# A change to a kernel

A Trainium2 kernel in raw Bass. Each change is traced through the code before it is run; then its result is given, and at the end why.

## The inputs

From the reference program:

~~~python
D_MODEL = 1024
BATCH = 1
SEQ = 256
DEPTH = 2
N_MIXERS = 2
N_LAYERS_A = (DEPTH + 1) // 2
N_LAYERS_B = DEPTH // 2
A_HEADS = 4
A_QK_DIM = D_MODEL // (2 * A_HEADS)
A_V_DIM = D_MODEL // A_HEADS
A_CHUNK = 128
A_HQ = A_HEADS * A_QK_DIM
A_HV = A_HEADS * A_V_DIM
A_IN_COLS = 2 * A_HQ + 2 * A_HV + 2 * A_HEADS
B_HEADS = 8
B_HEAD_DIM = D_MODEL // (2 * B_HEADS)
B_V_DIM = 2 * B_HEAD_DIM
B_ROT_DIM = B_HEAD_DIM // 4
ROPE_THETA = 500000.0
Q_BLOCK = 128
B_IN_COLS = 3 * D_MODEL
N_EXPERTS = 16
N_GROUPS = 4
EXPERTS_PER_GROUP = N_EXPERTS // N_GROUPS
TOP_K = 2
D_EXPERT = 512
MOE_BLOCK = 128
EPS = 1e-6
RW_HEADS = 8
RW_HEAD = 64
RW_DIM = RW_HEADS * RW_HEAD
RW_LORA_W = 64
RW_LORA_A = 64
RW_LORA_G = 128
RW_SPLITS = [RW_DIM, 2 * RW_DIM, 3 * RW_DIM, 3 * RW_DIM + RW_LORA_W,
             3 * RW_DIM + RW_LORA_W + RW_LORA_A]
SG_GROUPS = 4
SG_CHUNK = 128
SG_GROUP_DIM = 128
SG_DIM = SG_GROUPS * SG_GROUP_DIM
AB_IN_DIM = AB_SHIFT_DIM + 2 * SG_DIM
MLA_HEADS = 16
def setup_inputs(seed=0):
    out = dict(first_inputs(seed))
    for name, value in second_inputs(seed + 1).items():
        if name != "x":
            out[name + "_2"] = value
    return out
def setup_inputs(seed=0):
    import zlib
    import numpy as np
    out = dict(_drawn_inputs(seed))
    spreads = {}
    factors = {'a_h_norm': 3.146,
     'b_q_norm': 5.425,
     'b_k_norm': 7.773,
     'b_lam_k1': 2.699,
     'b_lam_k2': 3.351,
     'b_o_norm': 3.678,
     'rw_w2_2': 8.0,
     'rw_a0_2': 2.877,
     'rw_k_k_2': 8.0,
     'rw_k_a_2': 4.887,
     'rw_gn_g_2': 8.0,
     'rw_gn_b_2': 7.707,
     'sg_ln_g_2': 8.0,
     'sg_ln_b_2': 8.0,
     'sg_b_2': 2.749,
     'mla_q_norm_2': 8.0,
     'mla_kv_norm_2': 8.0,
     'moe_b_group_2': 8.0,
     'moe_b_expert_2': 8.0}
    for name, (base, spread) in spreads.items():
        noise = np.random.default_rng([zlib.crc32(name.encode()), seed]).standard_normal(out[name].shape)
        drawn = base * np.exp(spread * noise) if base else spread * noise
        out[name] = jnp.asarray(drawn.astype(out[name].dtype))
    for name, factor in factors.items():
        out[name] = (out[name] * factor).astype(out[name].dtype)
    return out
~~~

## The kernel

This version passes the check below. Parts that the changes do not touch are left out, as marked.

~~~python
from contextlib import ExitStack, contextmanager
import math
import numpy as np
import concourse.bass as bass
from concourse import mybir
F32 = mybir.dt.float32
I32 = mybir.dt.int32
ALU = mybir.AluOpType
ACT = mybir.ActivationFunctionType
AX_X = mybir.AxisListType.X
P = 128
D = 1024
KT = D // P
S = 256
TT = S // P
RING = 6
SLOT = 4096
BUF = 2048
# ... lines 19 to 28 left out
EPS_COL, LN_EPS_COL, GN_EPS_COL, ONE_COL, WARM_COL = 26, 27, 28, 29, 30
# ... lines 30 to 32 left out
MAXLEFT = 14
# ... lines 34 to 76 left out
    names, at, parts = {}, 0, []
# ... lines 78 to 108 left out
def stage(nc, tag, names):
    names = names.split()
    with ExitStack() as held:
        sems = [held.enter_context(nc.semaphore(f"{tag}_{n}", num=STAGE_SEM0 + i)) for i, n in enumerate(names)]
        with nc.Block() as block:
            yield (block, *sems)
        nc.all_engine_barrier(sems_to_clear=range(STAGE_SEM0, STAGE_SEM0 + len(names)))
# ... lines 116 to 133 left out
class Chip:
    def __init__(self, nc, t, ctx, cnames):
        self.nc, self.t = nc, t
        def sb(name, shape, dt=F32):
            return ctx.enter_context(nc.sbuf_tensor(name, shape, dt))
        self.ring = sb("ring", [P, RING, SLOT])
        self.X = sb("X", [P, KT, S])
        self.H = sb("H", [P, KT, S])
        self.big = sb("scratch", [P, NBUF * BUF])
        self.B = [self.big[:, i * BUF:(i + 1) * BUF] for i in range(NBUF)]
        self.PS = ctx.enter_context(nc.psum_tensor("PS", [P, 8, BANK], F32))
# ... lines 145 to 161 left out
        self.plan = []
        self.used = 0
# ... lines 164 to 169 left out
        at, _ = VCOL[name]
        return self.vec[:, at + j:at + j + w]
    def const(self, name):
        at, w = self.cnames[name]
        return self.consts[:, at:at + w]
    def row(self, name, j=0, w=None):
        at, ww = RCOL[name]
        w = ww if w is None else w
        return self.t["rows"][0:1, at + j:at + j + w].to_broadcast([P, w])
    def unit(self, u):
        _, a, b = self.plan[u].shape
        return self.ring[:, u % RING, 0:a * b].rearrange("p (a b) -> p a b", b=b)
    def loaded(self, eng, u):
        eng.wait_ge(self.slot_loaded[u % RING], 16 * (u // RING + 1))
    def freed(self, u):
        return self.slot_free[u % RING]
# ... lines 186 to 192 left out
        x, at = self.spare_plan[self.spare_used][i]
        _, a, b = x.shape
# ... lines 195 to 199 left out
    def catch_up(self, sp, most=RING):
# ... lines 201 to 203 left out
    def refill(self, sp, u0, n):
        for u in range(u0, u0 + n):
            self.load(sp, u + RING)
def w_units(w, widths=None):
    k, n = w.shape
    v = w.rearrange("(k p) n -> p k n", p=P)
    out, at = [], 0
    widths = widths or [min(SLOT // (k // P), n)] * (n // min(SLOT // (k // P), n))
    for b in widths:
        out.append(v[:, :, at:at + b])
        at += b
    assert at == n
    return out
def project(C, tag, tiles, units, evict, on="act", nb=4, loads=(), late={}, late_evict=None,
            vector=None, vector_end=None, scalar_at={}, tensor_at={}, tensor_end=None, vector_at={}):
    nc = C.nc
    u0 = C.used
    last_of = {}
    for i, (u, _, _, _) in enumerate(tiles):
        if u is not None:
            last_of[u] = i
    with stage(nc, tag, "chain summed evicted late_evicted aside reply landed") as (
            block, chain, summed, evicted, late_evicted, aside, reply, landed):
        @block.sync
        def _(sp):
            for dst, src in loads:
                sp.dma_start(dst, src).then_inc(landed, 16)
            C.catch_up(sp)
            C.refill(sp, u0, units)
            if loads:
                sp.wait_ge(landed, 16 * len(loads))
# ... lines 235 to 240 left out
        def _(pe):
            seen = -1
            for i, (u, pairs, M, N) in enumerate(tiles):
                if i in tensor_at:
                    tensor_at[i](pe, aside, reply)
                if u is not None and u > seen:
                    C.loaded(pe, u0 + u)
                    seen = u
                if i >= nb:
                    gone(pe, i - nb)
                if late.get(i) is not None:
                    gone(pe, late[i]) if late[i] >= 0 else pe.wait_ge(aside, -late[i])
                for k, (lhsT, rhs) in enumerate(pairs):
                    sides = lhsT if isinstance(lhsT, list) else [lhsT]
                    m = M // len(sides)
                    for x, w in enumerate(sides):
                        last = nc.tensor.matmul(C.PS[m * x:m * x + m, i % nb, 0:N], w, rhs,
                                                start=(k == 0), stop=(k == len(pairs) - 1))
                last.then_inc(summed, 1)
            if tensor_end:
                tensor_end(pe, aside, reply)
# ... lines 262 to 278 left out
            def _(act):
                evictions(act)
        else:
            @block.vector
            def _(dve):
                evictions(dve)
        if late or vector:
            @block.vector
            def _(dve):
                link = linker(dve, chain)
                if vector:
                    vector(dve, link, evicted, aside, reply, landed)
                for i in sorted(late):
                    dve.wait_ge(summed, i + 1)
                    late_evict(link, i, C.PS[0:tiles[i][2], i % nb, 0:tiles[i][3]]).then_inc(late_evicted, 1)
                if vector_end:
                    vector_end(dve, link, evicted)
    C.used += units
def cm_tiles(C, u, x, cols=None, m=P, kt=KT, at=0):
    w = C.unit(C.used + u)
    cols = cols or w.shape[2] - at
    return [(u, [(w[:, k, at + j * m:at + (j + 1) * m], x[:, k, :]) for k in range(kt)], m, S)
            for j in range(cols // m)]
def tm_tiles(C, u, x, kt=KT, cols=slice(None)):
    w = C.unit(C.used + u)
    return [(u, [(x[:, k, tt * P:(tt + 1) * P], w[:, k, cols]) for k in range(kt)], P, w[:, 0, cols].free_size())
            for tt in range(TT)]
def norm(C, tag, src, groups, per, mat, n, eps, sq, out, post=None, affine=None, center=None, floor=None,
# ... lines 307 to 309 left out
    src, sq = v(src), v(sq)
    x = src if center is None else v(center)
    gb = min(2, groups)
# ... lines 313 to 316 left out
    with stage(nc, tag, "chain made mean_sum centered squared square_sum logged root scaled landed normed logits") as (
# ... lines 318 to 322 left out
            def _(sp):
                for dst, s in loads:
                    sp.dma_start(dst, s).then_inc(landed, 16)
                C.catch_up(sp, 2)
                for i in ahead:
                    C.load_spare(sp, i)
                if loads:
                    sp.wait_ge(landed, 16 * len(loads))
# ... lines 331 to 363 left out
        def _(act):
# ... lines 365 to 373 left out
            for b in range(banks):
                o, total = out[:, b * gb:b * gb + gb, :], sums[:, b * gb:b * gb + gb, :]
                act.wait_ge(square_sum, b + 1)
                bias = {} if eps is None else dict(bias=C.small[:, eps:eps + 1])
# ... lines 378 to 384 left out
            if affine is not None:
                dst, _, bias = affine
# ... lines 387 to 423 left out
class Router:
    def __init__(self, outputs, groups):
        self.outputs, self.groups = outputs, groups
    def weights(self, C, k, w):
        return C.B[8][:, k * self.outputs:k * self.outputs + w]
    def bias(self, C):
# ... lines 430 to 434 left out
def modulated_norm(C, tag, gain, shift, scale, loads=(), before=None, ahead=(), router=None):
# ... lines 436 to 443 left out
def layer_norm(C, tag, src, g, b, loads=(), before=None, ahead=(), router=None):
# ... lines 445 to 447 left out
def ada_unit(C, pe, at, u, last_u=23):
# ... lines 449 to 454 left out
    last.then_inc(C.freed(at), 1)
# ... lines 456 to 460 left out
        last = C.nc.vector.tensor_scalar(acc, w[:, k, :], c, None, ALU.mult) if k == 0 else \
# ... lines 462 to 467 left out
        last = C.nc.tensor.matmul(C.PS[:, bank, at + j:at + j + 1], fold[:, j * P:(j + 1) * P], C.ones[:, 0:1],
                                  start=True, stop=True)
# ... lines 470 to 474 left out
def begin(C):
    nc, t = C.nc, C.t
    rows = C.B[8][:, 512:1024]
    gain, shift, scale = C.v("norm1", 0, 8), C.mod[:, 0:8], C.mod[:, 8:16]
    a, r, SQ = C.small[:, 0:KT], C.B[1][:, 0:S], tiles3(C.B[0])
    first = [(C.vec[:, :], t["vec"]), (C.ident[:, :], C.const("ident")), (C.ones[:, :], C.const("ones"))]
    later = [(C.ones64[:, :], C.const("ones64"))] + mlstm_loads(C)
    names = "chain small_in x_in cleared silu windowed squared square_sum logged root scaled summed taken turned modulated"
    with stage(nc, "begin", names) as (block, chain, small_in, x_in, cleared, silu, windowed, squared, square_sum, logged,
                                       root, scaled, summed, taken, turned, modulated):
        @block.sync
        def _(sp):
            for dst, s in first:
                sp.dma_start(dst, s).then_inc(small_in, 16)
            C.load(sp, 0)
            sp.dma_start(C.X[:, :, :], t["x_T"]).then_inc(x_in, 16)
            C.load(sp, 1)
            for u in range(2, RING):
                C.loaded(sp, u - 2)
                C.load(sp, u)
                if u == FIRST:
                    for dst, s in later:
                        sp.dma_start(dst, s).then_inc(C.later_in, 16)
            C.later = 16 * len(later)
            C.refill(sp, 0, FIRST)
        @block.scalar
        def _(act):
            act.wait_ge(small_in, 16 * len(first))
            nc.scalar.activation(C.small[:, 8:16], C.v("c", 0, 8), ACT.Silu).then_inc(silu, 1)
            act.wait_ge(x_in, 16)
            for j in range(0, KT, 2):
                nc.scalar.activation(SQ[:, j:j + 2, :], C.X[:, j:j + 2, :], ACT.Square).then_inc(squared, 1)
            act.wait_ge(square_sum, 1)
            act.wait_ge(cleared, 3)
            nc.scalar.activation(r, C.PS[:, 0, 0:S], ACT.Ln, scale=1.0 / D, bias=C.small[:, EPS_COL:EPS_COL + 1]).then_inc(logged, 1)
            act.wait_ge(logged, 1)
            nc.scalar.activation(r, r, ACT.Exp, scale=-0.5).then_inc(root, 1)
            act.wait_ge(summed, 1)
            nc.scalar.copy(rows, C.PS[:, ADA_BANK, :]).then_inc(taken, 1)
            act.wait_ge(modulated, 1)
            for k in range(0, KT, 2):
                nc.scalar.activation(C.H[:, k, :], C.H[:, k, :], ACT.Identity, scale=a[:, k:k + 1], bias=shift[:, k:k + 1])
        @block.tensor
        def _(pe):
            pe.wait_ge(windowed, 2)
            for u in range(FIRST):
                if u == 2:
                    for j in range(KT):
                        if j % 2 == 0:
                            pe.wait_ge(squared, j // 2 + 1)
                        last = nc.tensor.matmul(C.PS[:, 0, 0:S], C.ones[:, :], SQ[:, j, :], start=(j == 0), stop=(j == KT - 1))
                    last.then_inc(square_sum, 1)
                ada_unit(C, pe, u, u, FIRST - 1)
            nc.tensor.transpose(C.PS[:, 2, 0:P], C.ident[:, :], C.ident[:, :]).then_inc(summed, 1)
            pe.wait_ge(taken, 1)
            for j in range(4):
                last = nc.tensor.transpose(C.PS[:, 1, j * P:(j + 1) * P], rows[:, j * P:(j + 1) * P], C.ident[:, :])
            last.then_inc(turned, 1)
        @block.vector
        def _(dve):
# ... lines 535 to 545 left out
            for k in range(KT):
                nc.vector.scalar_tensor_tensor(C.H[:, k, :], C.X[:, k, :], gain[:, k:k + 1], r, ALU.mult, ALU.mult).then_inc(scaled, 1)
# ... lines 548 to 552 left out
            link(nc.vector.tensor_scalar(a, scale, 1.0, None, ALU.add))
            dve.wait_ge(scaled, KT)
            dve.sem_inc(modulated, 1)
            for k in range(1, KT, 2):
                nc.vector.tensor_scalar(C.H[:, k, :], C.H[:, k, :], a[:, k:k + 1], shift[:, k:k + 1], ALU.mult, ALU.add)
    C.used += FIRST
def add_residual(C, gate):
    def evict(dve, i, ps):
        return C.nc.vector.scalar_tensor_tensor(C.X[:, i, :], ps, gate[:, i:i + 1], C.X[:, i, :], ALU.mult, ALU.add)
    return evict
def add_alpha(C, dst):
# ... lines 564 to 570 stand in the diff
    W = maps * 2 * P
    E = [buf[:, i * W:(i + 1) * W].rearrange("p (m k) -> p m k", m=maps) for i in range(4)]
    at = 4 * W
    PT = [buf[:, at + i * 2 * P:at + (i + 1) * 2 * P].rearrange("p (b q) -> p b q", b=2) for i in range(2)]
    at += 4 * P
# ... lines 576 to 588 stand in the diff
                    if i >= ahead:
                        pe.wait_ge(expd, i - ahead + 1)
                    for m in range(maps):
                        pairs = scores(h, m, qb, nks[i])
                        for k, (lhsT, rhs) in enumerate(pairs):
# ... lines 594 to 599 stand in the diff
                    if j >= 2:
                        pe.wait_ge(probs_T, j - 1)
                    for b in range(nks[j]):
# ... lines 603 to 608 stand in the diff
                    pe.wait_ge(probs_T, j + 1)
                    if j >= 2:
                        pe.wait_ge(out, j - 1)
                    for x in range(len(values(h, 0))):
                        for b in range(nks[j]):
                            vv, M, col = values(h, b)[x]
# ... lines 615 to 620 stand in the diff
            for i in range(n + 2):
                j = i - 2
                if i < n:
                    nk = nks[i]
                    dve.wait_ge(scored, i + 1)
                    if causal:
                        diag = bank(i, (nk - 1) * P, nk * P)
                        masked = mark(nc.vector.tensor_tensor(diag, diag, mask.unsqueeze(1).to_broadcast([P, maps, P]), ALU.add))
                if j >= 0:
                    e, s = E[j % 4], sm[j % 4]
                    w = nks[j] * P
                    dve.wait_ge(expd, j + 1)
                    inverse = mark(nc.vector.reciprocal(s, s))
                if i < n:
                    if causal:
                        need(masked)
                    if i >= 4:
                        dve.wait_ge(expd, i - 3)
                    top = mark(nc.vector.tensor_reduce(mx[i % 4], bank(i, 0, nk * P), AX_X, ALU.max))
                if j >= 0:
                    need(inverse)
                    if maps == 2:
                        second = mark(nc.vector.tensor_scalar(e[:, 1, 0:w], e[:, 1, 0:w], s[:, 1:2], lam, ALU.mult, ALU.mult))
                    else:
                        nc.vector.tensor_scalar(e[:, 0, 0:w], e[:, 0, 0:w], s[:, 0:1], None, ALU.mult).then_inc(probs, 1)
                if i < n:
                    need(top)
                    nc.vector.tensor_scalar(mx[i % 4], mx[i % 4], -scale, None, ALU.mult).then_inc(limit, 1)
                if j >= 0 and maps == 2:
# ... lines 650 to 655 stand in the diff
            for i in range(n + 4):
                if 3 <= i < n + 3:
                    j = i - 3
                    act.wait_ge(transposed, j + 1)
                    if j >= 2:
                        act.wait_ge(pv_done, j - 1)
                    nc.scalar.copy(PT[j % 2][:, 0:nks[j], :],
                                   C.PS[:, 2 + j % 2, 0:nks[j] * P].rearrange("p (b q) -> p b q", q=P)).then_inc(probs_T, 1)
                if i >= 4:
                    j = i - 4
                    h, qb = items[j]
                    act.wait_ge(pv_done, j + 1)
                    _, M, _ = values(h, 0)[0]
                    parts = len(values(h, 0))
                    nc.scalar.copy(dest(h, qb), C.PS[0:M, 4 + j % 2, 0:parts * P].rearrange(
                        "p (b q) -> p b q", b=parts)).then_inc(out, 1)
                if i < n:
                    act.wait_ge(limit, i + 1)
                    if i >= 4:
                        act.wait_ge(transposed, i - 3)
                    for m in range(maps):
                        last = nc.scalar.activation(E[i % 4][:, m, 0:nks[i] * P], C.PS[:, first[i % ahead] + m, 0:nks[i] * P],
# ... lines 678 to 683 stand in the diff
    t, misc = C.t, C.B[4]
    gates = t["a_w_in"].rearrange("(k p) n -> p k n", p=P)[:, :, 3072:3080]
    return [(misc[:, 32 * g:32 * g + 32].rearrange("p (k n) -> p k n", n=4), gates[:, :, 4 * g:4 * g + 4]) for g in range(2)] + [
            (misc[0:4, 64:64 + 512].rearrange("p (h m) -> p h m", h=4),
             C.const("sel")[0:4, :].rearrange("p (h m) -> p h m", h=4)),
# ... lines 689 to 692 left out
def mlstm(C):
    nc = C.nc
    Q, K_ = tiles3(C.B[0], 0, 4), tiles3(C.B[0], 4, 4)
    V = C.B[1].rearrange("p (t v) -> p t v", t=TT)
    O = tiles3(C.B[2])
    NUM = tiles3(C.B[3])
# ... lines 699 to 705 left out
    at = [i for i, x in enumerate(ML_UNITS) if x == "w"]
    tiles = cm_tiles(C, at[0], C.H) + cm_tiles(C, at[1], C.H) + tm_tiles(C, at[2], C.H) + tm_tiles(C, at[3], C.H) \
        + cm_tiles(C, at[4], C.H) + cm_tiles(C, at[5], C.H) \
        + [(None, [(misc[:, 4 * k:4 * k + 36], C.H[:, k, :]) for k in range(KT)], 36, S)]
    def evict(act, i, ps):
# ... lines 711 to 723 left out
    def fold(dve, link, evicted, aside, reply, landed):
        for n, at in enumerate(fold_at):
            link(ada_fold(C, dve, link, at, FOLD[n]))
            dve.sem_inc(C.freed(at), 1)
            dve.sem_inc(aside, 1)
# ... lines 729 to 738 left out
    with stage(nc, "ml_gate", "chain abs_z log1p u_ready u_T rows_taken rows_T") as (
            block, chain, abs_z, log1p, u_ready, u_T, rows_taken, rows_T):
        @block.vector
        def _(dve):
# ... lines 743 to 746 left out
            dve.sem_inc(abs_z, 1)
# ... lines 748 to 751 left out
            dve.sem_inc(u_ready, 1)
# ... lines 753 to 755 left out
            dve.sem_inc(u_ready, 1)
# ... lines 757 to 764 left out
        def _(act):
            nc.scalar.copy(rows, C.PS[:, ADA_BANK, :]).then_inc(rows_taken, 1)
            act.wait_ge(abs_z, 1)
            nc.scalar.activation(tmp, tmp, ACT.Exp, scale=-1.0).then_inc(log1p, 1)
            act.wait_ge(log1p, 1)
            nc.scalar.activation(tmp, tmp, ACT.Ln, bias=1.0).then_inc(log1p, 1)
            act.wait_ge(u_ready, 2)
            nc.scalar.activation(emt, emt, ACT.Exp)
        @block.tensor
        def _(pe):
            pe.wait_ge(rows_taken, 1)
            for j in range(4):
                last = nc.tensor.transpose(C.PS[:, 1, j * P:(j + 1) * P], rows[:, j * P:(j + 1) * P], C.ident[:, :])
            last.then_inc(rows_T, 1)
            pe.wait_ge(u_ready, 1)
            for tt in range(TT):
                last = nc.tensor.transpose(C.PS[:, 0, 4 * tt:4 * tt + 4], u[:, tt * P:(tt + 1) * P], C.ident[0:4, 0:4])
            last.then_inc(u_T, 1)
# ... lines 783 to 790 left out
    with stage(nc, "ml_mix", names) as (block, chain, bcast, scored, lowered, expd, weighted, summed, abs_den, divided, gated,
                                        squared, square_sum, logged, root):
        @block.tensor
        def _(pe):
            for h in range(4):
                nc.tensor.matmul(C.PS[:, h, :], sel[:, h, :], limits, start=True, stop=True).then_inc(bcast, 1)
                nc.tensor.matmul(C.PS[:, 4 + h, 0:S], K_[:, h, 0:P], Q[:, h, :], start=True, stop=True)
                nc.tensor.matmul(C.PS[:, 4 + h, S:W3], K_[:, h, P:S], Q[:, h, P:S], start=True, stop=True).then_inc(scored, 1)
# ... lines 799 to 818 left out
        def _(act):
            for h in range(4):
                act.wait_ge(bcast, h + 1)
                nc.scalar.activation(Dm[h][:, 0:S], C.PS[:, h, 0:S], ACT.Relu, bias=ucol[:, h:h + 1], scale=-1.0)
                nc.scalar.activation(Dm[h][:, S:W3], C.PS[:, h, P:S], ACT.Relu, bias=ucol[:, 4 + h:5 + h],
                                     scale=-1.0).then_inc(lowered, 1)
# ... lines 825 to 837 left out
            for b in range(2):
                act.wait_ge(square_sum, 2 * b + 2)
                nc.scalar.activation(R4[:, 2 * b:2 * b + 2, :], C.PS[:, 2 * b:2 * b + 2, 0:S], ACT.Ln,
                                     bias=C.small[:, EPS_COL:EPS_COL + 1], scale=1.0 / 256).then_inc(logged, 1)
# ... lines 842 to 845 left out
        def _(pool):
            for h in range(4):
                pool.wait_ge(divided, h + 1)
                w = slice(2 * h, 2 * h + 2)
                nc.gpsimd.tensor_tensor(O[:, w, :], O[:, w, :], NUM[:, w, :], ALU.mult).then_inc(gated, 1)
# ... lines 851 to 873 left out
    tiles = cm_tiles(C, 0, NUM) + cm_tiles(C, 1, NUM)
# ... lines 875 to 879 left out
def diff_attention(C):
    nc = C.nc
    Q, K_ = tiles3(C.B[0]), tiles3(C.B[1])
    V = C.B[2].rearrange("p (t v) -> p t v", t=TT)
    O = tiles3(C.B[3])
    m = C.B[9]
    rot, mask, inv = m[:, 0:P], m[:, P:2 * P], m[:, 256:257]
# ... lines 887 to 890 left out
    at = [i for i, x in enumerate(DA_UNITS) if x == "w"]
    tiles = sum([cm_tiles(C, u, C.H) for u in at[0:4]], []) + tm_tiles(C, at[4], C.H) + tm_tiles(C, at[5], C.H)
    fold_at = [C.used + i for i, x in enumerate(DA_UNITS) if x == "a"]
    HELD = [C.B[8][:, i * 512:(i + 1) * 512] for i in range(4)]
    def evict(act, i, ps):
# ... lines 896 to 899 left out
        a, tt = divmod(i - 16, 2)
# ... lines 901 to 930 left out
    for n, (X, gain) in enumerate(((Q, C.v("b_q_norm")), (K_, C.v("b_k_norm")))):
# ... lines 932 to 935 left out
    with ExitStack() as held:
# ... lines 937 to 941 left out
        def log(act, c):
            act.wait_ge(square_sum, c + 1)
            nc.scalar.activation(chunks[c][3], two(4 + c % 2), ACT.Ln, bias=C.small[:, EPS_COL:EPS_COL + 1],
                                 scale=1.0 / 64).then_inc(logged, 1)
# ... lines 946 to 980 left out
        def vector_part(dve, link, evicted, aside, reply, landed):
# ... lines 982 to 987 left out
            for cs in (range(4), range(4, 8)):
# ... lines 989 to 991 left out
                for c in cs:
                    x, gain, _, r = chunks[c]
                    dve.wait_ge(root, c + 1)
                    nc.vector.scalar_tensor_tensor(x, x, gain, r, ALU.mult, ALU.mult).then_inc(normed, 1)
# ... lines 996 to 1013 left out
    at = [i for i, x in enumerate(DA_OUT_UNITS) if x == "w"]
    fold_out = [C.used + i for i, x in enumerate(DA_OUT_UNITS) if x == "a"]
    LAST = [C.B[0][:, i * 512:(i + 1) * 512] for i in range(4)]
    def fold_one(n):
        def f(dve, link, aside, reply):
            link(ada_fold(C, dve, link, fold_out[n], LAST[n]))
            dve.sem_inc(C.freed(fold_out[n]), 1)
            dve.sem_inc(aside, 1)
# ... lines 1022 to 1030 left out
    project(C, "da_out", cm_tiles(C, at[0], O) + cm_tiles(C, at[1], O), len(DA_OUT_UNITS), add_residual(C, C.mod[:, 64:72]),
            on="dve", loads=moe1_loads(C), vector_at={0: fold_one(0), 1: fold_one(1), 3: fold_one(2), 5: fold_one(3), 8: biased},
# ... lines 1033 to 1037 left out
def mla(C):
# ... lines 1039 to 1041 left out
    V = C.B[4].rearrange("p (t v) -> p t v", t=TT)
    CQ, CKV = tiles3(C.B[5], 0, 2), tiles3(C.B[5], 2, 2)
    kpe = C.B[5][:, 4 * S:5 * S]
    R = tiles3(C.B[5], 5, 2)
    O = tiles3(C.B[6])
    m = C.B[9]
    mask = m[:, P:2 * P]
    cos, sin = m[:, 256:512], m[:, 512:768]
    WQ = C.big[:, 6 * BUF:8 * BUF].rearrange("p (k h c) -> p k h c", k=2, c=P)
    WK = C.B[8][:, 0:1024].rearrange("p (k c) -> p k c", c=P)
    T = C.B[8][:, 1024:2048].rearrange("p (n h t) -> p n h t", n=2, h=2)
    SQ = C.H[:, :, :].rearrange("p j t -> p (j t)")[:, 0:1024]
    u0 = C.used
    tiles = cm_tiles(C, 0, C.X) + [(None, [(WK[:, k, :], C.X[:, k, :]) for k in range(KT)], P, S)]
    def with_turned(dve, aside, w, src, u):
        C.loaded(dve, u)
        nc.vector.tensor_copy(w[:, :, 96:112], src[:, :, 80:96]).then_inc(aside, 1)
        nc.vector.tensor_copy(w[:, :, 112:128], src[:, :, 64:80]).then_inc(aside, 1)
        nc.vector.tensor_copy(w[:, :, 0:96], src).then_inc(aside, 1)
    def weights(dve, link, evicted, aside, reply, landed):
        with_turned(dve, aside, WK, C.unit(u0 + 1), u0 + 1)
        dve.wait_ge(aside, 3)
        dve.sem_inc(C.freed(u0 + 1), 1)
# ... lines 1065 to 1067 left out
        dve.sem_inc(C.freed(u0 + 2), 1)
    def key_weights(pe, aside, reply):
        pe.wait_ge(aside, 3)
    def evict(act, i, ps):
# ... lines 1072 to 1079 left out
    both = tiles3(C.B[5], 0, 4)
    norm(C, "mla_n", both, 2, 2, C.ones[:, :], 256, EPS_COL, SQ, R, post)
    wkv = C.unit(C.used + 1)
    tiles = [(None, [(WQ[:, k, h, :], CQ[:, k, :]) for k in range(2)], P, S) for h in range(16)]
    tiles += [(1, [([wkv[:, k, x * P:x * P + 64] for x in (h, h + 1)], CKV[:, k, :]) for k in range(2)], P, S) for h in range(0, 16, 2)]
    tiles += [(1, [(CKV[:, k, tt * P:(tt + 1) * P], wkv[:, k, g * 1024:(g + 1) * 1024].rearrange("p (h c) -> p h c", c=P)[:, :, 64:128])
                   for k in range(2)], P, 512)
              for g in range(2) for tt in range(TT)]
    def evict(act, i, ps):
# ... lines 1089 to 1095 left out
        g, tt = divmod(i - 24, 2)
        return nc.scalar.copy(V[:, tt, g * 512:(g + 1) * 512], ps)
    r, turned = slice(64, 96), slice(96, 128)
    def ropes(dve, link, evicted, aside, reply, landed):
# ... lines 1100 to 1102 left out
            link(nc.vector.tensor_tensor(x[r], x[r], tmp[r], ALU.add))
        rope(kpe, T[:, 0, 0, :], lambda y: y)
        for g in range(2):
            nc.vector.tensor_copy(KS[g][r, :, :], kpe[r, :].unsqueeze(1).to_broadcast([32, 8, S]))
        for j in range(8):
# ... lines 1108 to 1142 stand in the diff
            held.enter_context(nc.semaphore(f"{tag}_ln_{n}")) for n in (
                "mean_sum", "centered", "squared", "square_sum", "logged", "root", "scaled", "normed"))
        def pe_means(pe, aside, reply):
            for j in range(KT):
                last = nc.tensor.matmul(means, C.ones[:, :], src[:, j, :], start=(j == 0), stop=(j == KT - 1))
            last.then_inc(mean_sum, 1)
        def pe_squares(pe, aside, reply):
            for j in range(KT):
                if j % 2 == 0:
                    pe.wait_ge(squared, j // 2 + 1)
                last = nc.tensor.matmul(squares, C.ones[:, :], sq[:, j, :], start=(j == 0), stop=(j == KT - 1))
            last.then_inc(square_sum, 1)
        def dve_norm(dve, link, evicted, aside, reply, landed):
            dve.wait_ge(mean_sum, 1)
            for j in range(0, KT, 2):
                nc.vector.scalar_tensor_tensor(cen[:, j:j + 2, :], means.unsqueeze(1).to_broadcast([P, 2, S]), -1.0 / D,
                                               src[:, j:j + 2, :], ALU.mult, ALU.add).then_inc(centered, 1)
            dve.wait_ge(centered, KT // 2)
            dve.wait_ge(root, 1)
            for j in range(KT):
                nc.vector.scalar_tensor_tensor(C.X[:, j, :], cen[:, j, :], gain[:, j:j + 1], r,
                                               ALU.mult, ALU.mult).then_inc(scaled, 1)
        def act_squares(act, aside, evicted):
            for j in range(0, KT, 2):
                act.wait_ge(centered, j // 2 + 1)
                nc.scalar.activation(sq[:, j:j + 2, :], cen[:, j:j + 2, :], ACT.Square).then_inc(squared, 1)
        def act_root(act, aside, evicted):
            act.wait_ge(square_sum, 1)
            nc.scalar.activation(r, squares, ACT.Ln, bias=C.small[:, LN_EPS_COL:LN_EPS_COL + 1], scale=1.0 / D).then_inc(logged, 1)
            act.wait_ge(logged, 1)
            nc.scalar.activation(r, r, ACT.Exp, scale=-0.5).then_inc(root, 1)
        def act_bias(act, aside, evicted):
            for j in range(KT):
                act.wait_ge(scaled, j + 1)
# ... lines 1177 to 1189 stand in the diff
class Moe:
    def __init__(self, C, E):
        self.E, self.cap = E, CAP
        self.wide = 4 if E == 16 else 3
        self.htok = C.B[6].rearrange("p (t d) -> p t d", t=TT)
        self.yacc = tiles3(C.B[7])
        b = C.big[:, 8 * BUF:10 * BUF]
# ... lines 1197 to 1214 left out
        self.slots = self.list_row[:, 760:760 + E]
# ... lines 1216 to 1237 left out
def route(C, tag, M, X, hier, ahead):
    nc = C.nc
    E, G = M.E, 4
# ... lines 1241 to 1247 left out
    def take(n, w=None):
        at = o[0]
        o[0] += TT * n
        return b[:, at:at + TT * n].rearrange("p (t n) -> p t n", t=TT)
# ... lines 1252 to 1261 left out
        def _(sp):
            for i in ahead:
                C.load_spare(sp, i)
# ... lines 1265 to 1283 left out
        def _(act):
            act.wait_ge(logits, 1)
            lps = C.PS[:, 0:2, 0:NL]
            if hier:
                nc.scalar.copy(lg, lps).then_inc(sig, 1)
            else:
                nc.scalar.activation(lg, lps, ACT.Sigmoid).then_inc(sig, 1)
            act.wait_ge(logits, 2)
            for tt in range(TT):
                nc.scalar.copy(M.htok[:, tt, :].rearrange("p (k j a) -> p j a k", k=KT, j=KT),
                               C.PS[:, 4 + 2 * tt:6 + 2 * tt, :].rearrange("p b (j a k) -> p (b j) a k", j=4, k=KT))
            if hier:
                act.wait_ge(ex, 1)
                nc.scalar.activation(ghot_in[:, 0:10], ghot_in[:, 0:10], ACT.Exp).then_inc(sig, 1)
# ... lines 1298 to 1362 left out
def order_experts(C, M, link):
# ... lines 1364 to 1366 left out
    key, rank, order, at, square = row(600, E), row(640, n), row(680, n), row(720, n), row(800, n * n)
    sq = square.rearrange("o (i j) -> o i j", i=n)
# ... lines 1369 to 1383 left out
def list_left(C, M, link):
# ... lines 1385 to 1387 left out
    live, before, key, one, first = (o1(i) for i in range(5))
# ... lines 1389 to 1401 left out
    for part in range(2):
        place = M.iota[0:1, part * m + 1:part * m + m + 1].unsqueeze(2).to_broadcast([1, m, n])
# ... lines 1404 to 1410 left out
    for tt in range(TT):
# ... lines 1412 to 1423 left out
def gather(C, M, w, done, rows=None):
# ... lines 1425 to 1427 left out
        for tt in range(TT):
            nc.tensor.matmul(C.PS[:, k // 4, (k % 4) * P:(k % 4) * P + w], M.htok[:, tt, k * P:(k + 1) * P],
                             M.pick[:, tt, 0:w], start=(tt == 0), stop=(tt == 1))
    for tt in range(TT):
        last = nc.tensor.transpose(C.PS[0:rows, 3, tt * P:(tt + 1) * P], M.pick_w[:, tt, 0:rows], C.ident[:, :])
    last.then_inc(done, 1)
def take_gathered(C, M, w, done, rows=None):
# ... lines 1435 to 1439 left out
def row_product(C, x, ws, bank, col=slice(None), ks=None):
# ... lines 1441 to 1451 left out
        for tt in range(TT):
            nc.tensor.matmul(C.PS[:, 0, 64 * k:64 * k + 64], M.htok[:, tt, k * P:(k + 1) * P], M.pick[:, tt, 0:64],
                             start=(tt == 0), stop=(tt == 1))
    for tt in range(TT):
        last = nc.tensor.transpose(C.PS[:, 1, tt * P:(tt + 1) * P], M.pick_w[:, tt, :], C.ident[:, :])
# ... lines 1457 to 1503 left out
        last = nc.tensor.transpose(C.PS[:, bank, f * P:f * P + w], M.act[0:w, f * P:(f + 1) * P], C.ident[0:w, 0:w])
# ... lines 1505 to 1509 left out
        last = nc.tensor.matmul(C.PS[:, bank, j * S:(j + 1) * S], M.yg[0:w, d * P:(d + 1) * P], gT[0:w, :],
                                start=True, stop=True)
# ... lines 1512 to 1516 left out
def experts(C, tag, M, sources, halves, left, left_gate, left_up):
    nc = C.nc
    E, u0, WIDE = M.E, C.used, M.wide
    pairs = E // 2
# ... lines 1521 to 1559 left out
        def place(n, base, j):
            return u0 + j if opening(n, base) else u0 + 3 + j
# ... lines 1562 to 1834 left out
    M = Moe(C, 16)
    route(C, tag + "r", M, C.H, False, (2,))
    gu, dn = moe1_rows(t, l)
    src = (lambda e: gu[e, :, 0:4, :], lambda e: gu[e, :, 4:8, :], lambda e: dn[e])
    both = M.ow_gu.rearrange("p (k n) -> p k n", k=KT)
# ... lines 1840 to 1848 left out
    M = Moe(C, 32)
    route(C, tag + "r", M, C.X, True, (1, 2))
    g, u, d = moe2_rows(t, l)
    src = (lambda e: g[e], lambda e: u[e], lambda e: d[e])
# ... lines 1853 to 1855 left out
    T = M.yacc
# ... lines 1857 to 1869 left out
def mixer_ab(C, close):
    nc = C.nc
    B = C.B
    half = lambda b, i: tiles3(b, 4 * i, 4)
    PR = C.big[:, 0:14 * S].rearrange("p (j t) -> p j t", t=S)
# ... lines 1875 to 1886 left out
    tiles = cm_tiles(C, 0, C.X) + tm_tiles(C, 1, C.X) + cm_tiles(C, 2, C.X)
# ... lines 1888 to 1923 left out
        both = lambda x: x.unsqueeze(1).to_broadcast([P, TT, 512])
# ... lines 1925 to 1938 left out
        g, tt = divmod(i - first_mix, 2)
# ... lines 1940 to 1952 left out
    tiles = [(None, [(w2[0:64, j * P:(j + 1) * P], PR[0:64, 12, :])], P, S) for j in range(4)] \
# ... lines 1954 to 1997 left out
        def _(pe):
            for j in range(4):
                last = nc.tensor.matmul(C.PS[:, j // 2, (j % 2) * S:(j % 2 + 1) * S], C.ones64[:, :], E[:, j, :],
                                        start=True, stop=True)
            last.then_inc(bonus, 1)
            for n, src in enumerate((v, Bs, Ks)):
                if n:
                    pe.wait_ge(made, n)
                for tt in range(TT):
                    for j in range(4):
                        last = nc.tensor.transpose(C.PS[:, 2 + 2 * n + tt, j * P:(j + 1) * P],
                                                   src[:, j, tt * P:(tt + 1) * P], C.ident[:, :])
                last.then_inc(turned, 1)
        @block.scalar
        def _(act):
            nc.scalar.activation(Bt, CS, ACT.Exp, scale=-1.0).then_inc(expd, 1)
            nc.scalar.activation(Rt, CS, ACT.Exp).then_inc(expd, 1)
            nc.scalar.activation(At, LW, ACT.Exp).then_inc(expd, 1)
            act.wait_ge(expd, 3)
            for n, dst in enumerate((Vtok, Btok, Ktok)):
                act.wait_ge(turned, n + 1)
                nc.scalar.copy(dst, C.PS[:, 2 + 2 * n:4 + 2 * n, :])
        @block.vector
        def _(dve):
            link = linker(dve, chain)
            dve.wait_ge(expd, 1)
            link(nc.vector.tensor_tensor(Kt, K2, Bt, ALU.mult))
            link(nc.vector.tensor_tensor(Bt, BV, Bt, ALU.mult))
            dve.wait_ge(expd, 2)
            link(nc.vector.tensor_copy(PC, by_chunk(Rt)[:, :, :, RC - 1]))
            nc.vector.tensor_tensor(by_chunk(Bs), by_chunk(Bt), to_end, ALU.mult).then_inc(made, 1)
            nc.vector.tensor_tensor(by_chunk(Ks), by_chunk(Kt), to_end, ALU.mult).then_inc(made, 1)
            dve.wait_ge(bonus, 1)
            nc.vector.tensor_tensor(BON, C.PS[:, 0:2, :].rearrange("p b (h t) -> p (b h) t", t=S), v, ALU.mult)
            nc.vector.tensor_tensor(Rt, r, Rt, ALU.mult)
            dve.wait_ge(expd, 3)
            nc.vector.scalar_tensor_tensor(At, At, -1.0, KK, ALU.mult, ALU.mult)
# ... lines 2035 to 2177 left out
        def _(pool):
            for tb in range(TT):
                for g in range(2):
                    pool.wait_ge(ut, 2 * tb + g + 1)
                    nc.gpsimd.tensor_tensor(WT[:, hs[g], :], UT[:, hs[g], :], ident4, ALU.add).then_inc(w_begun, 1)
# ... lines 2183 to 2205 left out
    unit = Hf[:, 0:64]
# ... lines 2207 to 2209 left out
    with stage(nc, "rw_seq", names) as (block, chain, united, diagonal, added_u, made_m, u_taken, m_taken, extra, r_ready, stepped,
# ... lines 2211 to 2279 left out
        def _(act):
            act.wait_ge(added_u, 1)
            for q in range(4):
                nc.scalar.copy(US[:, :, q, :, :], C.PS[:, 4 + q, :].rearrange("p (t j v) -> p t j v", t=TT, j=4)).then_inc(u_taken, 1)
            act.wait_ge(shown, 1)
            nc.scalar.copy(YT[64:128, :, :], C.PS[64:128, 2:4, :].rearrange("p b (j t) -> p (b j) t", t=S))
        @block.gpsimd
        def _(pool):
            nc.gpsimd.tensor_tensor(unit, C.ident[:, 0:64], C.ident[:, 64:128], ALU.add).then_inc(united, 1)
            pool.wait_ge(united, 1)
            nc.gpsimd.tensor_tensor(DG, unit.unsqueeze(1).unsqueeze(1).to_broadcast([P, NC, 4, 64]),
                                    PCc.unsqueeze(3).to_broadcast([P, NC, 4, 64]), ALU.mult).then_inc(diagonal, 1)
# ... lines 2292 to 2326 left out
    T = tiles3(B[0])
    project(C, "ab_out", cm_tiles(C, 0, MIX) + cm_tiles(C, 1, MIX), 2, add_alpha(C, T), on="dve",
            loads=cross_attention_loads(C))
    return T
def weight_plan(t):
    plan, spare, dynamic = [], [], set()
    def experts_of(parts, n, buffers):
        units = [w for e in range(0, n, 2) for x in parts for w in (x[e], x[e + 1])]
        spare.append(list(zip(units[3:6], buffers)))
        dynamic.update(range(len(plan) + 3, len(plan) + len(units) - 3))
        return units[0:3] + units[6:]
    def mixed(order, w):
        return [next(w if x == "w" else ada) for x in order]
    ada = iter(w_units(t["w_ada"][0]) + w_units(t["w_ada"][1]))
    plan += [next(ada) for _ in range(FIRST)]
    for l in range(2):
        if l == 0:
            plan += mixed(ML_UNITS, iter(w_units(t["a_w_in"][:, 0:3072]))) + w_units(t["a_w_out"])
        else:
            plan += mixed(DA_UNITS, iter(w_units(t["b_w_in"]))) + mixed(DA_OUT_UNITS, iter(w_units(t["b_w_out"])))
        gu, dn = moe1_rows(t, l)
        plan += experts_of((gu[:, :, 0:4, :], gu[:, :, 4:8, :], dn), 16, (1, 2, 0))
    for l in range(2):
        if l == 0:
            w = w_units(t["ab_w_in_2"], [512, 512, 512, 256, 512, 512])
            plan += w[4:6] + w[3:4] + w[0:3] + w_units(t["ab_w_out_2"])
# ... lines 2353 to 2360 stand in the diff
    with ExitStack() as ctx:
        C = Chip(nc, t, ctx, cnames)
        C.plan, C.spare_plan, C.dynamic = weight_plan(t)
        begin(C)
        close = None
        for l in range(2):
            mod = C.mod[:, 48 * l:48 * l + 48]
            if l:
                modulated_norm(C, f"n1_{l}", C.v("norm1", 8 * l, 8), mod[:, 0:8], mod[:, 8:16], (), close)
            (mlstm, diff_attention)[l](C)
            modulated_norm(C, f"n2_{l}", C.v("norm2", 8 * l, 8), mod[:, 24:32], mod[:, 32:40], ahead=(0, 1), router=ROUTER1)
            close = moe1(C, f"moe1_{l}", l)
# ... lines 2373 to 2379 stand in the diff
        assert C.used == len(C.plan)
        with stage(nc, "end", "stored") as (block, stored):
            @block.sync
            def _(sp):
                sp.dma_start(out, C.X[:, :, :]).then_inc(stored, 16)
                sp.wait_ge(stored, 16)
def column(a):
    return np.ascontiguousarray(np.asarray(a, np.float32).reshape(-1, P).T)
def lay_out(x):
    parts = []
    for n, w in VECTORS:
        if n == "b_if":
            a = np.zeros((P, 2), np.float32)
            a[0:4] = np.asarray(x["a_b_if"]).reshape(2, 4).T
# ... lines 2394 to 2437 left out
~~~

## The check

Each version is built for the chip and then run in the instruction-level simulator with its race detector on. The run must end, and the outputs must be finite and agree with the reference within bounds. A version can fail by a data race, a semaphore race, a deadlock, NaN or inf, wrong values, a read of memory that it has not written, or a refusal by the build. The simulator fills memory that was never written with NaN and refuses most reads of bytes that still belong to an earlier tile. The race detector takes semaphore waits and drains, with what follows from them, as order. Queue order serves between TensorE's matmuls and transposes, except in the row-tile case below; on another engine it does not order a compute instruction's write after an earlier compute instruction's read, whatever the distance. It also counts as data races, when nothing orders them, two engines on one PSUM bank and 32-partition quadrant, reads included; two matmuls from different row tiles of one tiling mode into one bank and quadrant; and two Pool instructions in which different Q7 cores both read or both write the same 16 partitions, the cores being counted from each operand's start partition. A wait on an engine's compute instruction covers its earlier compute instructions. Most reads of SBUF or PSUM bytes last written under another tensor's name are refused, padding included.

## Change 1, to the kernel above

~~~diff
--- before.py
+++ after.py
@@ -564,7 +564,40 @@
     def evict(dve, i, ps):
         return C.nc.vector.scalar_tensor_tensor(dst[:, i, :], C.X[:, i, :], ALPHA, ps, ALU.mult, ALU.add)
     return evict
-def attention(C, tag, items, scale, causal, maps, scores, values, combine, buf, mask):
+FILL_BANKS = (6, 7)
+class Filler:
+    def __init__(self, C, tiles, slots):
+        self.C, self.tiles, self.slots = C, tiles, slots
+        self.at = self.slot = self.seen = 0
+    def place(self, t):
+        return self.C.PS[:, FILL_BANKS[t % 2], 0:S]
+    def fill(self, pe, made, taken):
+        self.slot += 1
+        upto = KT * len(self.tiles) * self.slot // self.slots
+        while self.at < upto:
+            t, k = divmod(self.at, KT)
+            u, pairs, _ = self.tiles[t]
+            if k == 0:
+                if t == 0 or u != self.tiles[t - 1][0]:
+                    self.C.loaded(pe, u)
+                if t >= 2:
+                    pe.wait_ge(taken, t - 1)
+            last = self.C.nc.tensor.matmul(self.place(t), *pairs[k], start=(k == 0), stop=(k == KT - 1))
+            if k == KT - 1:
+                last.then_inc(made, 1)
+            self.at += 1
+    def made_in(self, slot):
+        return len(self.tiles) * slot // self.slots
+    def take(self, dve, made, taken, upto):
+        while self.seen < upto:
+            t = self.seen
+            dve.wait_ge(made, t + 1)
+            u, _, dst = self.tiles[t]
+            if t + 1 == len(self.tiles) or self.tiles[t + 1][0] != u:
+                dve.sem_inc(self.C.freed(u), 1)
+            self.C.nc.vector.tensor_copy(dst, self.place(t)).then_inc(taken, 1)
+            self.seen += 1
+def attention(C, tag, items, scale, causal, maps, scores, values, combine, buf, mask, fill=()):
     nc = C.nc
     dest, lam = combine
     n = len(items)
@@ -576,13 +609,22 @@
     mx = [buf[:, at + 2 * i:at + 2 * i + maps] for i in range(4)]
     sm = [buf[:, at + 8 + 2 * i:at + 8 + 2 * i + maps] for i in range(4)]
     nks = [(qb + 1 if causal else TT) for _, qb in items]
-    first = ((0, 1, 6, 7), (0, 6))[maps - 1]
+    first = ((0, 1) if fill else (0, 1, 6, 7), (0, 6))[maps - 1]
     ahead = len(first)
     bank = lambda i, w0, w1: C.PS[:, first[i % ahead]:first[i % ahead] + maps, w0:w1]
-    with stage(nc, tag, "chain scored limit expd probs transposed probs_T pv_done out") as (
-            block, chain, scored, limit, expd, probs, transposed, probs_T, pv_done, out):
+    filler = Filler(C, fill, 3 * n)
+    units = sorted({u for u, _, _ in fill})
+    with stage(nc, tag, "chain scored limit expd probs transposed probs_T pv_done out fill_made fill_taken") as (
+            block, chain, scored, limit, expd, probs, transposed, probs_T, pv_done, out, fill_made, fill_taken):
+        if fill:
+            @block.sync
+            def _(sp):
+                C.refill(sp, units[0], len(units))
         @block.tensor
         def _(pe):
+            def between(i):
+                if fill and i < n:
+                    filler.fill(pe, fill_made, fill_taken)
             for i in range(n + 4):
                 if i < n:
                     h, qb = items[i]
@@ -594,6 +636,7 @@
                             last = nc.tensor.matmul(C.PS[:, first[i % ahead] + m, 0:nks[i] * P], lhsT, rhs,
                                                     start=(k == 0), stop=(k == len(pairs) - 1))
                     last.then_inc(scored, 1)
+                between(i)
                 if 3 <= i < n + 3:
                     j = i - 3
                     pe.wait_ge(probs, j + 1)
@@ -603,6 +646,7 @@
                         last = nc.tensor.transpose(C.PS[:, 2 + j % 2, b * P:(b + 1) * P],
                                                    E[j % 4][:, 0, b * P:(b + 1) * P], C.ident[:, :])
                     last.then_inc(transposed, 1)
+                between(i)
                 if i >= 4:
                     j = i - 4
                     h, qb = items[j]
@@ -615,6 +659,7 @@
                             last = nc.tensor.matmul(C.PS[0:M, 4 + j % 2, col * P:(col + 1) * P], vv,
                                                     PT[j % 2][:, b, :], start=(b == 0), stop=(b == nks[j] - 1))
                     last.then_inc(pv_done, 1)
+                between(i)
         @block.vector
         def _(dve):
             mark, need = marker(dve, chain)
@@ -650,6 +695,9 @@
                     need(second)
                     nc.vector.scalar_tensor_tensor(e[:, 0, 0:w], e[:, 0, 0:w], s[:, 0:1], e[:, 1, 0:w],
                                                    ALU.mult, ALU.subtract).then_inc(probs, 1)
+                if fill and i < n:
+                    filler.take(dve, fill_made, fill_taken, filler.made_in(3 * (i - 1)))
+            filler.take(dve, fill_made, fill_taken, len(fill))
         @block.scalar
         def _(act):
             warm(C, ACT.Exp)
@@ -678,6 +726,7 @@
                                                     ACT.Exp, bias=mx[i % 4][:, m:m + 1], scale=scale,
                                                     accum_out=sm[i % 4][:, m:m + 1])
                     last.then_inc(expd, 1)
+    C.used += len(units)
 def tiles3(x, j0=0, n=KT):
     return x[:, j0 * S:(j0 + n) * S].rearrange("p (j t) -> p j t", t=S)
 def mlstm_loads(C):
@@ -1108,35 +1157,42 @@
             dve.wait_ge(evicted, 2 * j + 2)
             rope(QS[j // 4][:, 2 * (j % 4):2 * (j % 4) + 2, :], T[:, j % 2, :, :],
                  lambda y: y.unsqueeze(1).to_broadcast([32, 2, S]))
-    project(C, "mla_qkv", tiles, 2, evict, nb=8, vector=ropes)
+    project(C, "mla_qkv", tiles, 2, evict, nb=8, vector=ropes, loads=[(C.H[:, :, :], C.t["mem_T"])])
+    XK, XV = tiles3(C.B[8]), C.B[5].rearrange("p (t v) -> p t v", t=TT)
+    u0 = C.used
+    fill = [(u0 + j // 4, [(C.unit(u0 + j // 4)[:, k, j % 4 * P:(j % 4 + 1) * P], C.H[:, k, :]) for k in range(KT)], XK[:, j, :])
+            for j in range(KT)]
+    fill += [(u0 + 2, [(C.H[:, k, tt * P:(tt + 1) * P], C.unit(u0 + 2)[:, k, a * S:(a + 1) * S]) for k in range(KT)],
+              XV[:, tt, a * S:(a + 1) * S]) for tt in range(TT) for a in range(2)]
     attention(C, "mla_att", [(h, qb) for h in range(16) for qb in range(TT)], 96 ** -0.5, True, 1,
               lambda h, mm, qb, nk: [(QS[h // 8][0:96, h % 8, qb * P:(qb + 1) * P], KS[h // 8][0:96, h % 8, 0:nk * P])],
               lambda h, kb: [(V[:, kb, h * 64:(h + 1) * 64], 64, 0)],
               (lambda h, qb: O[64 * (h % 2):64 * (h % 2) + 64, h // 2:h // 2 + 1, qb * P:(qb + 1) * P], None),
-              C.big[:, 7 * BUF:9 * BUF], mask)
+              C.B[7], mask, fill)
     T = tiles3(C.B[0])
-    project(C, "mla_out", cm_tiles(C, 0, O) + cm_tiles(C, 1, O), 2, add_alpha(C, T), on="dve",
-            loads=cross_attention_loads(C))
+    project(C, "mla_out", cm_tiles(C, 0, O) + cm_tiles(C, 1, O), 2, add_alpha(C, T), on="dve")
     return T
 def cross_attention_loads(C):
     return [(tiles3(C.B[5]), C.t["mem_T"])]
-def cross_attention(C, tag, src, gain, bias):
+def cross_attention(C, tag, src, gain, bias, made=False):
     nc = C.nc
-    M = tiles3(C.B[5])
-    Q, K_ = tiles3(C.B[1]), tiles3(C.B[2])
-    V = C.B[3].rearrange("p (t v) -> p t v", t=TT)
-    O = tiles3(C.B[4])
-    tiles = cm_tiles(C, 0, M) + cm_tiles(C, 1, M) + tm_tiles(C, 2, M) + tm_tiles(C, 3, M)
+    Q, O = tiles3(C.B[1]), tiles3(C.B[4])
+    M, K_, V = (C.H[:, :, :], tiles3(C.B[8]), C.B[5]) if made else (tiles3(C.B[5]), tiles3(C.B[2]), C.B[3])
+    V = V.rearrange("p (t v) -> p t v", t=TT)
+    units = 3 if made else 6
+    tiles = [] if made else cm_tiles(C, 0, M) + cm_tiles(C, 1, M) + tm_tiles(C, 2, M)
+    keys = 0 if made else 8
+    tiles += tm_tiles(C, units - 3, M)
     first_q = len(tiles)
-    tiles += cm_tiles(C, 4, C.X) + cm_tiles(C, 5, C.X)
+    tiles += cm_tiles(C, units - 2, C.X) + cm_tiles(C, units - 1, C.X)
     def evict(act, i, ps):
-        if i < 8:
+        if i < keys:
             return nc.scalar.copy(K_[:, i, :], ps)
         if i >= first_q:
             return nc.scalar.copy(Q[:, i - first_q, :], ps)
-        a, tt = divmod(i - 8, 2)
+        a, tt = divmod(i - first_q + 4, 2)
         return nc.scalar.copy(V[:, tt, a * 512:(a + 1) * 512], ps)
-    cen, sq, r = tiles3(C.B[6]), tiles3(C.B[7]), C.B[8][:, 0:S]
+    cen, sq, r = tiles3(C.B[6]), tiles3(C.B[7]), C.B[9][:, 0:S]
     means, squares = C.PS[:, 4, 0:S], C.PS[:, 5, 0:S]
     with ExitStack() as held:
         mean_sum, centered, squared, square_sum, logged, root, scaled, normed = (
@@ -1177,13 +1233,15 @@
                 nc.scalar.activation(C.X[:, j, :], C.X[:, j, :], ACT.Identity, bias=bias[:, j:j + 1]).then_inc(normed, 1)
         def pe_wait(pe, aside, reply):
             pe.wait_ge(normed, KT)
-        project(C, tag + "in", tiles, 6, evict, vector=dve_norm,
-                tensor_at={1: pe_means, 3: pe_squares, first_q: pe_wait},
-                scalar_at={1: act_squares, 3: act_root, 5: act_bias})
+        if made:
+            at = dict(tensor_at={0: pe_means, 1: pe_squares, first_q: pe_wait}, scalar_at={0: act_squares, 1: act_root, 2: act_bias})
+        else:
+            at = dict(tensor_at={1: pe_means, 3: pe_squares, first_q: pe_wait}, scalar_at={1: act_squares, 3: act_root, 5: act_bias})
+        project(C, tag + "in", tiles, units, evict, vector=dve_norm, **at)
     attention(C, tag + "att", [(h, qb) for h in range(4) for qb in range(TT)], 256 ** -0.5, False, 1,
               lambda h, mm, qb, nk: [(Q[:, 2 * h + k, qb * P:(qb + 1) * P], K_[:, 2 * h + k, :]) for k in range(2)],
               lambda h, kb: [(V[:, kb, h * 256 + x * P:h * 256 + (x + 1) * P], P, x) for x in range(2)],
-              (lambda h, qb: O[:, 2 * h:2 * h + 2, qb * P:(qb + 1) * P], None), C.big[:, 5 * BUF:7 * BUF], None)
+              (lambda h, qb: O[:, 2 * h:2 * h + 2, qb * P:(qb + 1) * P], None), C.B[6], None)
     T = tiles3(C.B[0])
     project(C, tag + "out", cm_tiles(C, 0, O) + cm_tiles(C, 1, O), 2, add_alpha(C, T), on="dve")
     return T
@@ -2353,8 +2411,9 @@
         else:
             w = t["mla_w_in_2"]
             plan += w_units(w[:, 0:512]) + [w.rearrange("(k p) n -> p k n", p=P)[:, :, 448:544]]
-            plan += w_units(t["mla_wq_b_2"]) + w_units(t["mla_wkv_b_2"]) + w_units(t["mla_w_out_2"])
-        plan += w_units(t["xa_wkv_2"][l]) + w_units(t["xa_wq_2"][l]) + w_units(t["xa_wo_2"][l])
+            plan += w_units(t["mla_wq_b_2"]) + w_units(t["mla_wkv_b_2"])
+            plan += w_units(t["xa_wkv_2"][l])[0:3] + w_units(t["mla_w_out_2"])
+        plan += w_units(t["xa_wkv_2"][l])[3 * l:] + w_units(t["xa_wq_2"][l]) + w_units(t["xa_wo_2"][l])
         plan += experts_of(moe2_rows(t, l), 32, (2, 0, 1))
     return plan, spare, dynamic
 def two_blocks(nc, t, cnames, out):
@@ -2373,7 +2432,7 @@
         for l in range(2):
             gb = lambda n: (C.v(f"ln{n}_g_2", 8 * l, 8), C.v(f"ln{n}_b_2", 8 * l, 8))
             T = mla(C) if l else mixer_ab(C, close)
-            T = cross_attention(C, f"xa{l}", T, *gb(1))
+            T = cross_attention(C, f"xa{l}", T, *gb(1), l > 0)
             layer_norm(C, f"ln2_{l}", T, *gb(2), moe2_loads(C, l), ahead=(0,), router=ROUTER2)
             T, last = moe2(C, f"moe2_{l}", l)
             layer_norm(C, f"ln3_{l}", T, *gb(3), (), last)
~~~

### Trace

Step 1. The diff, in order.
- New `Filler`: PSUM banks 6 and 7, columns 0:256, semaphores `fill_made` and `fill_taken`, ring slots, `C.freed`.
- `attention`: new `fill` argument. With `fill`, `first` becomes banks (0, 1). Two semaphore names, a sync block with `refill`, three `between(i)` calls on PE, `take` on DVE, and `C.used += len(units)`.
- `mla_qkv`: loads `mem_T` into `C.H`.
- `fill`: 8 key tiles into B[8], 4 value tiles into B[5].
- `mla_att`: scratch shrinks to B[7]. `mla_out` loses its loads.
- `cross_attention`: `made` form with M=H, K=B[8], V=B[5], 3 units. `r` moves from B[8] to B[9], the `tensor_at`/`scalar_at` keys change, and attention scratch becomes B[6].
- `weight_plan`: three `xa_wkv` units move ahead of `mla_w_out`. The caller passes `l > 0`.

Step 2. Does the halved scratch fit? With maps=1, W = 256. E takes 4·256 = 1024 columns and PT takes 2·256 = 512, giving 1536. `mx` and `sm` end by 1536+16 = 1552, below BUF = 2048. In both calls, O (B[6] for mla, B[4] for xa) is outside the scratch.

Step 3. Plan against use. Call mla's first unit a0. The plan is a0 `w_in`, a1 the 448:544 strip, a2 `wq_b`, a3 `wkv_b`, a4..a6 `xa_wkv` 0..2, a7 and a8 `w_out`, a9 `xa_wkv[3:]`, then wq and wo. The first project uses two units, and `wkv = C.unit(C.used + 1)` is a3, with `project(..., 2, ...)`. So `u0 = C.used` for the fill is a4. Keys use `u0 + j // 4` (a4, a5) and values use a6, columns 0:512 in two halves of 256. `C.used += 3` gives a7 for `mla_out`. In xa, `units - 3` = 0 is a9, then a10 and a11 for Q. For l=0, `[3 * l:]` is the whole list, six units as before. The number of units before the experts is unchanged, so `dynamic` positions hold.

Step 4. The value eviction in xa. With made, `first_q` = 2: i=0 gives divmod(2, 2) = (1, 0) and i=1 gives (1, 1), so columns 512:1024 are filled. For l=0, `first_q` = 12, so i−12+4 = i−8 as before. `keys` = 0 sends none of the tiles to K_. The fill writes all eight K tiles and V columns 0:512 for both tt.

Step 5. Who writes H, and is it intact? `loads=[(C.H[:, :, :], C.t["mem_T"])]` is issued in `mla_qkv`, and `sp.wait_ge(landed, 16 * len(loads))` precedes the stage's barrier. The earlier user, SQ in `mla_n`, is a barrier behind. `ropes` takes its temporaries from T in B[8]. No printed line of `mla_att`, `mla_out` or xa writes H before its last read.

Step 6. Destinations. B[8] held WK and T; B[5] held CQ, CKV, kpe and R. Their last printed readers are in `mla_qkv`, before the attention stage. `mla_out` writes B[0] only. xa writes X, B[6], B[7], B[9], B[1] and B[5] columns 512 on. The `r` move out of B[8] is what keeps K alive. The mask in B[9] is last read in `mla_att`. For l=0, B[9]'s loads by mixer lines are out of sight; moe2's own loads come later, in `ln2_0`.

Step 7. Fill counts. n = 32, slots = 96, tiles = 12, so `upto` = 8·12·slot//96 = slot: one matmul per `between`. Tile t ends at slot 8(t+1), and `made_in(slot)` = slot//8. At DVE i=0 this is −3·12//96 = −1, no take. At i=4, `made_in(9)` = 1 and DVE waits `made` 1, raised at slot 8 in PE iteration 2. At i=31, `made_in(90)` = 11. The final `take` waits for 12, raised at slot 96 in PE iteration 31.

Step 8. Can PE and DVE block each other? PE waits `taken` t−1 at slot 8t+1. For t=2 that is slot 17, iteration 5; tile 0 is taken at DVE i=4. For t=5: slot 41, iteration 13, against tile 3 (slot 32) taken at i=12. For t=11: slot 89, iteration 29, against tile 9 (slot 80) taken at i=28. DVE iteration i−1 needs `scored` i, from PE iteration i−1, and `expd` i−2. ACT's exponential of item i−3 needs only PE work of iterations up to i−3. No cycle forms.

Step 9. Two score banks instead of four. PE at i waits `expd` i−1, meaning item i−2's exponential has finished. ACT needed `limit` for it, which needed `need(top)`, so the DVE reduction is finished too. Item i−2's exponential follows PE iteration i−2's scores; its `transposed` wait, i−5, is also met by then. At i=2, `expd` 1 needs only item 0. Closed without a race or a hang.

Step 10. PSUM. Scores use 0 and 1, transposes 2 and 3, PV 4 and 5, fill 6 and 7. Tile t reuses tile t−2's bank after `pe.wait_ge(taken, t - 1)`. DVE reads after `dve.wait_ge(made, t + 1)`. Each fill group has its own bank while open, so its `start` clears no other group's bits; the Trainium skill's PSUM page makes that clear bank-wide. The interleaved groups lie in other banks.

Step 11. Ring. `C.loaded(pe, u)` stands before t=0, 4 and 8. `freed` is raised once per unit, at t=3, 7 and 11, after `made` covers the unit's last matmul. Sync's `refill(sp, a4, 3)` loads a10..a12 on those. a6 came by the refill of a0. The bookkeeping inside `load` and `catch_up` is left out.

Step 12. xa hooks. PE runs means before tile 0, squares before tile 1, and waits `normed` before tile 2. ACT's `act_bias` sits at key 2. If hooks ran after the wait for the tile's own `summed`, PE at tile 2 would await `normed` while ACT awaited `summed` 3: a hang. The loop is left out. In `da_out`, `vector_at` has key 8 with tiles 0..7, which fits hooks placed before a tile with one past the end; the PE loop also calls its hook first. On that reading: DVE centres after means, ACT squares at 0, PE sums them, ACT roots at 1, DVE scales, ACT biases at 2, PE proceeds. Means and squares use banks 4 and 5, tiles use 0..3.

Step 13. Other calls. With an empty fill, `units` is empty, no sync block is made, and `take(..., 0)` does nothing. Eleven stage names are fewer than the fifteen of `begin`. DVE `tensor_copy` from fp32 PSUM to SBUF is legal.

Step 14. Weighing. No printed line yields a fault. The riskiest new access is PE's reuse of banks 6 and 7, closed by `pe.wait_ge(taken, t - 1)`. The residual doubt is the unseen hook order in step 12. The forecast is a pass.

Verdict before the run: it passes the check (chance of passing: 84 in 100).

### Result

The version passed the check. It also gave the right result on a Trainium2 chip.

## Why change 1 passed

A near version failed with a data race:

~~~text
PsumBankConflict: PSUM bank conflict (core 0): DVE READ(PS) and the earlier PE WRITE(PS) both use PSUM bank 7, partitions 0-31, and nothing orders them: the earlier instruction is PE instruction #5396 and engine DVE is only synchronized with PE instructions through #5388.
Prior Instruction I-13226 :  PE Matmult out=[dt.float32@PS_set+3840:[[4096, 128], [1, 256]]] in=[dt.float32@H_set+1792:[[2048, 128], [1, 256]], dt.float32@ring_set+16000:[[24576, 128], [1, 128]]] start_tensor_calc=False stop_tensor_calc=True tile_size=(128, 128) tile_position=(0, 0)  update:S[mla_att_fill_made]++1
[cut]
~~~

From that version to this one:

~~~diff
--- before.py
+++ after.py
@@ -565,5 +565,5 @@
         return C.nc.vector.scalar_tensor_tensor(dst[:, i, :], C.X[:, i, :], ALPHA, ps, ALU.mult, ALU.add)
     return evict
-FILL_BANK = 7
+FILL_BANKS = (6, 7)
 class Filler:
     def __init__(self, C, tiles, slots):
@@ -571,5 +571,5 @@
         self.at = self.slot = self.seen = 0
     def place(self, t):
-        return self.C.PS[:, FILL_BANK, t % 2 * S:(t % 2 + 1) * S]
+        return self.C.PS[:, FILL_BANKS[t % 2], 0:S]
     def fill(self, pe, made, taken):
         self.slot += 1
@@ -610,5 +610,5 @@
     sm = [buf[:, at + 8 + 2 * i:at + 8 + 2 * i + maps] for i in range(4)]
     nks = [(qb + 1 if causal else TT) for _, qb in items]
-    first = ((0, 1, 6) if fill else (0, 1, 6, 7), (0, 6))[maps - 1]
+    first = ((0, 1) if fill else (0, 1, 6, 7), (0, 6))[maps - 1]
     ahead = len(first)
     bank = lambda i, w0, w1: C.PS[:, first[i % ahead]:first[i % ahead] + maps, w0:w1]
~~~

The fragile place is the filler's traffic between PE and DVE. In `take`, `dve.wait_ge(made, t + 1)` orders the copy after tile t, but PE may already be running tile t+1: the wait `pe.wait_ge(taken, t - 1)` in `fill`, with t+1 in place of t, asks only for `taken` t, which covers the copies of tiles up to t−1. The copy of t and the matmuls of t+1 may therefore overlap, which is allowed only in different banks. `FILL_BANKS[t % 2]` gives banks 6 and 7. Tile t+2, the next in t's bank, waits for `taken` t+1, after t's copy.

The near version had the same waits but `PS[:, FILL_BANK, t % 2 * S:(t % 2 + 1) * S]`, two halves of bank 7. Its message names a PE write at PS+3840 = 7·512+256, the odd half, with H+1792 = 7·256 (k=7) and the `mla_att_fill_made` increment: the last matmul of an odd tile. The DVE read is not printed; it is likely the `tensor_copy` of the preceding even tile. Disjoint columns do not help. The rule, in the message and in the Trainium skill's PSUM page, goes by bank and 32-partition quadrant, reads included.

Using bank 6 requires taking it from the scores: `(0, 1) if fill`. Two score banks stay safe through `pe.wait_ge(expd, i - ahead + 1)`.

The trace in hindsight. Step 10 decided it: separate fill banks, the `made` wait before the read and the `taken` wait before reuse. It did not spell out that the copy of t may overlap the matmuls of t+1, the case the near version fails on. The slot and iteration numbers of steps 7 to 9 recount correctly.

Step 3 is false in "is the whole list, six units as before": `w_units(t["xa_wkv_2"][l])[3 * l:]` gives four units for l=0; six comes only with the two of wq. Step 6's list "xa writes X, B[6], B[7], B[9], B[1] and B[5]" omits B[4] (O) and B[0] (T); neither holds the new K or V.

Steps 6, 11 and 12 rested on left-out lines. The pass settles for this build that the hook order does not hang and the ring bookkeeping holds.

To carry over. When a change lets PE fill one PSUM tile while another engine reads the previous one, check that the two lie in different banks, not merely different columns, and that reuse of a bank waits for its reader.
